# A change to a kernel

A Trainium2 kernel in raw Bass. Each change is traced through the code before it is run; then its result is given, and at the end why.

## The inputs

From the reference program:

~~~python
D_MODEL = 1024
BATCH = 1
SEQ = 512
DEPTH = 2
DEC_BATCH = 1
DEC_SEQ = 32
PAST_LEN = 1024
CHUNK = 64
N_EVEN = (DEPTH + 1) // 2
N_ODD = DEPTH // 2
D_A = D_MODEL // 2
D_B = D_MODEL // 2
CONV_A_WIDTH = 31
POOL_WINDOWS = (2, 4, 8, 16)
N_POOL_GROUPS = len(POOL_WINDOWS)
D_POOL_GROUP = D_B // N_POOL_GROUPS
POOL_BUF = max(POOL_WINDOWS) - 1
D_IN_EVEN = 2 * D_A + D_B
D_C = D_MODEL
CONV_C_WIDTH = 3
PEER_HEADS = 8
PEER_NKEYS = 128
PEER_EXPERTS = PEER_NKEYS * PEER_NKEYS
PEER_TOPK = 16
PEER_DQ = 256
PEER_DHALF = PEER_DQ // 2
PEER_BLOCK = 128
N_MOD = 6
EPS = 1e-6
kernel_name = 'hybrid_conv_pool_peer_stream_step'
~~~

The reference program's inputs, by name, type and shape:

~~~text
x_prompt: float32 [1, 512, 1024]
x_sample: float32 [1, 32, 1024]
state_conv_a: float32 [1, 1, 30, 512]
state_pool_b: float32 [1, 1, 15, 512]
state_conv_c: float32 [1, 1, 2, 1024]
c_prompt: float32 [1, 1024]
c_sample: float32 [1, 1024]
norm_mix_g: float32 [2, 1024]
norm_ffn_g: float32 [2, 1024]
w_ada: float32 [2, 1024, 6144]
b_ada: float32 [2, 6144]
w_in_even: float32 [1, 1024, 1536]
dw_a: float32 [1, 31, 512]
db_a: float32 [1, 512]
ln_a_g: float32 [1, 512]
ln_a_b: float32 [1, 512]
w_pool: float32 [1, 4, 128, 128]
pool_scale: float32 [1, 512]
w_out_even: float32 [1, 1024, 1024]
w_in_odd: float32 [1, 1024, 3072]
dw_c: float32 [1, 3, 1024]
w_out_odd: float32 [1, 1024, 1024]
peer_wq: float32 [2, 1024, 2048]
peer_k1: float32 [2, 8, 128, 128]
peer_k2: float32 [2, 8, 128, 128]
peer_u: float32 [2, 16384, 1024]
peer_v: float32 [2, 16384, 1024]
final_g: float32 [1024]
~~~

## The kernel

This version passes the check below. Parts that the changes do not touch are left out, as marked.

~~~python
from contextlib import ExitStack, contextmanager
import numpy as np
import concourse.bass as bass
from concourse import mybir
ALU = mybir.AluOpType
ACT = mybir.ActivationFunctionType
AX = mybir.AxisListType
F32 = mybir.dt.float32
F16 = mybir.dt.float16
U32 = mybir.dt.uint32
P = 128
D = 1024
KD = D // P
LAYERS = 2
NP_, NS_ = 512, 32
T = NP_ + NS_
HALF = T // 2
DA = 512
KA = DA // P
WA, WC = 31, 3
WINDOWS = (2, 4, 8, 16)
PB = max(WINDOWS) - 1
HEADS, NKEYS, TOPK = 8, 128, 16
# ... lines 24 to 28 left out
PAIRS = 4
U_SCALE, W_SCALE = 32.0, 16.0
# ... lines 31 to 35 left out
QBUF = 4
SAMPLE = 4
ROUTE = (SAMPLE, 0, 1, 2, 3)
SPAN = {SAMPLE: 4, 0: 7, 1: 7, 2: 6, 3: 6}
TILE_BATCHES = {t: (NS_ if t == SAMPLE else P) // BATCH for t in ROUTE}
NBATCH = sum(TILE_BATCHES.values())
ADA_SLOTS, IN_SLOTS, OUT_SLOTS, Q_SLOTS = 12, (3, 6), 2, 4
BEFORE = ((5, 4), (5 + GROUPS + 6, 4 + GROUPS + 6))
EARLY = 4
# ... lines 45 to 50 stand in the diff
FREE_FROM, LAST_FREE = 9, 14
CORNER = max(WINDOWS)
ODD_ORDER = (2, 3, 4, 5, 0, 1)
EA_PAD, EB_PAD, EC_PAD = WA - 1, PB, WC - 1
EA_W, EB_W, EC_W = T + 2 * EA_PAD, T + 2 * EB_PAD, T + 2 * EC_PAD
VECTORS = [("norm_mix_g", LAYERS * KD), ("norm_ffn_g", LAYERS * KD), ("b_ada", LAYERS * 6 * KD), ("db_a", KA),
           ("ln_a_g", KA), ("ln_a_b", KA), ("pool_scale", KA), ("final_g", KD), ("dw_a", KA * WA),
           ("dw_c", KD * WC), ("c", KD * 2)]
# ... lines 59 to 66 left out
    def at(self, ahead=0):
# ... lines 68 to 87 left out
class Walk:
    def __init__(self):
        self.use, self.act, self.dve = Count(), Count(), Count()
    def take(self, reader, n=1):
        self.use.n += n
        (self.act if reader == "act" else self.dve).n += n
        return self.use.n - 1
# ... lines 95 to 98 left out
def gate_steps(tile, i, j):
    if tile == SAMPLE:
        return range(j, j + 1) if i == SPAN[tile] - 1 else range(0)
    first = i - (SPAN[tile] - 2)
# ... lines 103 to 142 left out
def place(u):
    return u % (PAIRS - 1) if u < FIRST_USES else u % PAIRS
def ada_group(s):
    return (s % 2, s // 2, 2) if s < EARLY else (s // 4 + 1, s % 4, 4)
def rows_by(turn):
    return 2 * (turn + 1) if turn < 2 else 4 * turn
def ada_buffer(s):
    if s < EARLY:
        return FIRST_SLOTS.index(s), None
    i = s - EARLY
    if i in (2, 3):
        return 2 + i, None
    if i < FREE_FROM:
        return (0, 1, 4, 5)[i % 4], s - 4
    if i < LAST_FREE:
        return (0, 6, 4, 5)[i % 4], s - 4 if i > FREE_FROM else None
# ... lines 159 to 165 stand in the diff
    for l in range(LAYERS):
        if l == 0:
            use += FIRST_USES + 2
            act += POOL_AT - 1
        else:
            use += 4 * IN_SLOTS[l]
            act += KD
        done = use + 4 - act
        use += 4 * OUT_SLOTS + 1
        residual.append((done, use - act))
# ... lines 176 to 185 left out
def build(nc, xT, vectors, state_a, state_b, state_c, w_pool, keys, whole_w, split_w, U, V,
          out_y, out_ap, out_as, out_bp, out_bs, out_cp, out_cs, gates_dram, act_dram, x_dram):
    with ExitStack() as ctx:
        def sb(name, shape, dt=F32):
            return ctx.enter_context(nc.sbuf_tensor(name, shape, dt))
        def sem(name):
            return ctx.enter_context(nc.semaphore(name))
        X = sb("X", [P, KD, T])
        H = sb("H", [P, KD, T])
        ACCF = sb("ACC", [P, KD * T])
        ACC = ACCF[:, :].rearrange("p (k t) -> p k t", k=KD)
        Z16 = ACCF[:, :].bitcast(F16).rearrange("p (s k t) -> p s k t", s=2, k=KD)
        ring = sb("ring", [P, RING, SLOT])
        keyT = sb("keyT", [P, NQ, NKEYS])
        vec = sb("vec", [P, VEC_N])
        wpool = sb("wpool", [P, KA, P])
        ones = sb("ones", [P, P])
        ident = sb("ident", [P, P])
        iota = sb("iota", [P, TOPK])
        pairs = sb("pairs", [P, P, 2], F16)
        mod = sb("mod", [P, LAYERS, 6 * KD, 2])
        scale = sb("scale", [P, LAYERS, 2, KD, 2])
# ... lines 208 to 213 stand in the diff
            v = arena[:, at:at + n]
            if dt is not F32:
                v = v.bitcast(dt)
            names = "abcd"[:len(shape)]
            if len(shape) > 1:
                sizes = {k: s for k, s in zip(names, shape)}
                v = v.rearrange(f"p ({' '.join(names)}) -> p {' '.join(names)}", **sizes)
            return v
        def vecs(name):
            at, n = VEC_AT[name]
            return vec[:, at:at + n]
        early = keyT[:, :, :].rearrange("p c n -> p (c n)")
        mod_rows = early[:, 0:1024].rearrange("p (b n) -> p b n", b=2)
        cact = early[:, 1024:1328].rearrange("p (k m) -> p k m", k=KD)
        pick_row = early[:, 1328:1336]
        inv_count = early[:, 1336:1400].rearrange("p (g t) -> p g t", g=KA)
        corner = early[:, 1400:1464].rearrange("p (g t) -> p g t", g=KA)
        EA = part(0, KA, EA_W)
        EB = part(2416, KA, EB_W)
        CONV = part(4712, KA, EB_W)
        YC = part(7008, KA, T)
        SQ = part(9184, KA, T)
        SG = part(11360, 2, T)
# ... lines 237 to 242 stand in the diff
        S = part(0, 4, NQ, NKEYS)
        S5 = part(8192, 4, NKEYS)
        QT = part(8704, QBUF, T)
        ZT = part(8704 + QBUF * T, 4, NKEYS)
        QS = part(8704 + QBUF * T + 4 * NKEYS, NQ, NS_)
        V16 = arena[:, 14848:15872].rearrange("p (t h j k) -> p t h j k", t=4, h=HEADS, j=2)
        V5 = part(15872, 2, 2, TOPK)
        I16 = arena[:, 15936:16960].bitcast(U32).rearrange("p (t h j k) -> p t h j k", t=4, h=HEADS, j=2)
        I5 = part(16960, 2, 2, TOPK, dt=U32)
        CAND = part(0, HEADS, TOPK * TOPK)
        ZAP = part(2048, HEADS, TOPK * TOPK)
        PICK = part(4096, P, TOPK)
        PLACE = part(6144, 2, P, dt=U32)
        PLF = part(6400, 2, P)
# ... lines 257 to 260 left out
        GT = part(17280, P)
# ... lines 262 to 266 left out
        GG = small[:, 400:528].rearrange("p (h k) -> p h k", h=HEADS)
# ... lines 268 to 275 left out
        WT = part(13056, 2 * 4 * T).bitcast(F16).rearrange("p (g s j t) -> p g s j t", g=2, s=2, j=4)
        raw = [ring[:, i, :] for i in range(2)]
        parts = [ring[:, 2 + i, :].bitcast(F16).rearrange("p (s n) -> p s n", s=2) for i in range(2)]
        PS = ctx.enter_context(nc.psum_tensor("PS", [P, PAIRS, 1024], F32))
        vec_in, x_in, state_in, pool_in, keys_in = (sem(x) for x in "vec_in x_in state_in pool_in keys_in".split())
        mm_done = sem("mm_done")
        act_read = sem("act_read")
        dve_read = sem("dve_read")
        consts_made, pads_made, c_in = sem("consts_made"), sem("pads_made"), sem("c_in")
        ada_in = [sem(f"ada_in{i}") for i in range(7)]
        early_high, early_split = sem("early_high"), sem("early_split")
        rows_done, rows_read, turn_done, turn_read = (sem(x) for x in "rows_done rows_read turn_done turn_read".split())
        pooled, z_made, z_high = sem("pooled"), sem("z_made"), sem("z_high")
        c_sigmoid, cact_ready, mod_ready = sem("c_sigmoid"), sem("cact_ready"), sem("mod_ready")
        x_ready, sq_ready, std_ready, xn_ready, h_ready = (sem(x) for x in "x_ready sq_ready std_ready xn_ready h_ready".split())
        glu_ready, conv_ready, centered, ln_sig, z_ready = (
            sem(x) for x in "glu_ready conv_ready centered ln_sig z_ready".split())
        shifted, exped, gates_ready = sem("shifted"), sem("exped"), sem("gates_ready")
        hot_ready, keys_found = sem("hot_ready"), sem("keys_found")
        g_written = [sem(f"g_written{i}") for i in range(2)]
        raw_in = [sem(f"raw_in{i}") for i in range(2)]
        high_made = [sem(f"high_made{i}") for i in range(2)]
        split = [sem(f"split{i}") for i in range(2)]
        act_stored = [sem(f"act_stored{i}") for i in range(2)]
        act_in = [sem(f"act_in{i}") for i in range(2)]
        x_stored, x_back = sem("x_stored"), sem("x_back")
        hm_high, hm_split = sem("hm_high"), sem("hm_split")
# ... lines 303 to 308 stand in the diff
        mod_at = {"sh1": 0, "sc1": 1, "g1": 2, "sh2": 3, "sc2": 4, "g2": 5}
        CONSTS = 5
        COLS = (slice(0, HALF), slice(HALF, T))
        HALF_SEG = (((0, HALF, 0),), ((HALF, NP_, 0), (NP_, T, 1)))
        PIECES = tuple((h, a, b, s) for h in range(2) for a, b, s in HALF_SEG[h])
        PASSES = ((0, 0), (0, 1), (1, 0))
        def ps(u, n=T):
            return PS[:, place(u), 0:n]
# ... lines 317 to 322 left out
        def _(sp):
# ... lines 324 to 338 left out
            for l in range(LAYERS):
# ... lines 340 to 378 left out
                for h in range(2):
                    sp.wait_ge(dve_read, RESIDUAL[l][h])
# ... lines 381 to 423 left out
                sp.wait_ge(mm_done, U_USE[l] + U_USES)
# ... lines 425 to 453 left out
        def _(pe):
            w, wts, lanes = Walk(), Count(2), (Count(), Count())
            last = [None] * PAIRS
            ada_arrived = [0] * 7
            def begin(reader):
                pair = place(w.use.n)
                if last[pair] is not None:
                    who, value = last[pair]
                    pe.wait_ge(act_read if who == "act" else dve_read, value)
                u = w.take(reader)
                last[pair] = (reader, (w.act if reader == "act" else w.dve).at())
                return u
# ... lines 466 to 473 left out
            def project(u, i, h, ks, start, stop, ready=None):
                for k in ks:
                    if ready is not None:
                        ready(k)
                    for c in range(2):
                        at = k * 512 + (2 * i + c) % 4 * P
                        for n, (pw, ph) in enumerate(PASSES):
                            mm = pe.matmul(ps_halves(u)[:, c, :], parts[i // 2][:, pw, at:at + P], Z16[:, ph, k, COLS[h]],
                                           start=(start and n == 0 and k == ks[0]), stop=(stop and n == 2 and k == ks[-1]))
                return mm
            def chunk_part(u, l, lane, c, ks, ready=None):
                m = c % 4
                for k in ks:
                    if ready is not None:
                        ready(k)
                    for n, (pw, ph) in enumerate(PASSES):
                        for half in range(2):
                            mm = pe.matmul(ps_halves(u)[:, half, :], parts[lane][:, pw, k * 512 + m * P:k * 512 + (m + 1) * P],
                                           HM[l][:, ph, k, COLS[half]], start=(k == n == 0), stop=(k == KD - 1 and n == 2))
                return mm
            def project_chunk(l, lane, c):
                u = begin("act" if l == 0 or KD <= c < 2 * KD else "dve")
                chunk_part(u, l, lane, c, range(KD)).then_inc(mm_done, 1)
# ... lines 497 to 499 left out
            def column_sums(u, src, ks, chunks, semaphore, value, gap=0):
                for k in ks:
                    pe.wait_ge(semaphore, value + k)
                    for a, b, s in SEG:
                        mm = pe.matmul(ps(u)[:, a:b], ones[:, :], src[:, k, a + s * gap:b + s * gap],
                                       start=(k == 0), stop=(k == chunks - 1))
                return mm
            def half_sums(norm, h, u):
                chunks = KD if norm % 2 else 2
                for k in range(chunks):
                    if norm % 2 == 0:
                        pe.wait_ge(squares_added, norm + h + 1)
                    elif k % 2 == 0:
                        pe.wait_ge(half_sq, 4 * (2 * norm + h) + k // 2 + 1)
                    mm = pe.matmul(ps_halves(u)[:, 0, :], ones[:, :], H[:, k, COLS[h]], start=(k == 0), stop=(k == chunks - 1))
                mm.then_inc(mm_done, 1)
            def second_half(l):
                for i in range(4):
                    project(begin("dve"), i, 1, range(KD), True, True).then_inc(mm_done, 1)
                    if i == 0:
                        half_sums(2 * l, 0, begin("dve"))
            def ada_rows(s):
                b, r, n = ada_group(s)
                i, _ = ada_buffer(s)
                ada_arrived[i] += 1
                if r == 0 and b:
                    pe.wait_ge(rows_read, b)
                pe.wait_ge(ada_in[i], 16 * ada_arrived[i])
                for k in range(KD):
                    at = k % 4 * 32
                    mm = pe.matmul(PS[at:at + 32, PAIRS - 1, 0:512], cact[:, k, 6 - 2 * r:38 - 2 * r],
                                   ada_at[i][:, k * 512:(k + 1) * 512], start=(r == 0 and k < 4), stop=(r == n - 1 and k >= 4))
                mm.then_inc(rows_done, 1)
            def ada_turn(b):
                if b:
                    pe.wait_ge(turn_read, b)
                pe.wait_ge(rows_read, b + 1)
                for m in range(4):
# ... lines 538 to 549 stand in the diff
                    if i == 0:
                        pe.wait_ge(h_split, (2 * norm + h) * KD + k + 1)
                    for c in range(2):
                        at = k * 512 + (2 * i + c) * P
                        for n, (pw, ph) in enumerate(PASSES):
                            mm = pe.matmul(ps_halves(u)[:, c, :], parts[0][:, pw, at:at + P], of(ph, k),
                                           start=(k == n == 0), stop=(k == KD - 1 and n == 2))
                mm.then_inc(mm_done, 1)
            def first_slot(norm, of):
                split_ready(0)
                for i, h in ((0, 0), (1, 0), (0, 1), (1, 1)):
                    first_pair(norm, i, h, lambda ph, k: of(h, ph, k))
                    if (i, h) == (0, 0):
                        half_sums(norm, 1, begin("dve"))
            def queries(l):
# ... lines 565 to 568 left out
                for c in range(4, NQ):
# ... lines 570 to 572 left out
                    u = begin("act")
                    for k in range(KD):
                        for n, (pw, ph) in enumerate(PASSES):
                            for half in range(2):
                                mm = pe.matmul(ps_halves(u)[:, half, :], parts[lane][:, pw, k * 512 + c % 4 * P:k * 512 + (c % 4 + 1) * P],
                                               H16[:, k, half, ph, :], start=(k == n == 0), stop=(k == KD - 1 and n == 2))
                    mm.then_inc(mm_done, 1)
# ... lines 580 to 583 left out
            def scores(l, c):
                u = begin("act")
                pe.wait_ge(act_read, Q_ACT[l] + QUERY_AT[c] + 1)
                for t in range(4):
                    mm = pe.matmul(PS[:, place(u), t * P:(t + 1) * P], QT[:, c % QBUF, t * P:(t + 1) * P], keyT[:, c, :],
                                   start=True, stop=True)
                mm.then_inc(mm_done, 1)
            def sample_scores(l):
                u = begin("act")
                pe.wait_ge(act_read, Q_ACT[l] + QUERY_AT[NQ - 1] + 1)
                for x in range(4):
                    for g in range(4):
                        c, at = 4 * g + x, g * NS_
                        mm = pe.matmul(PS[at:at + NS_, place(u), x * NKEYS:(x + 1) * NKEYS], QS[:, c, :], keyT[:, c, :],
                                       start=True, stop=True)
                mm.then_inc(mm_done, 1)
            def u_block(lane, j):
                u = begin("act")
                for k in range(KD):
                    for n, (pu, ph) in enumerate(PASSES):
                        for half in range(2):
                            mm = pe.matmul(ps_halves(u)[:, half, :], parts[lane][:, pu, k * 512 + j * P:k * 512 + (j + 1) * P],
                                           H16[:, k, half, ph, :],
                                           start=(k == n == 0), stop=(k == KD - 1 and n == 2))
                mm.then_inc(mm_done, 1)
            def turn_picks(n, sample):
# ... lines 610 to 612 left out
                if sample:
                    for g in range(4):
# ... lines 615 to 618 left out
                        mm = pe.matmul(PS[at:at + NS_, place(u), 2 * P:2 * P + NS_], GG[:, 0:2, :].rearrange("p h k -> p (h k)"),
                                       ident[:, at:at + NS_], start=True, stop=True)
                else:
                    for j in range(2):
                        pe.transpose(ps(u)[:, j * P:(j + 1) * P], KEYS[:, j, :], ident[:, :])
                    mm = pe.transpose(ps(u)[:, 2 * P:3 * P], GG.rearrange("p h k -> p (h k)"), ident[:, :])
                mm.then_inc(mm_done, 1)
            def gate_step(buf, half):
                u = begin("act")
                for i in range(SUB):
                    b, e = 4 * half + i // 2, i % 2
                    for n in range(2):
                        mm = pe.matmul(ps(u, 1024)[:, i * P:(i + 1) * P], E2[:, buf, b, :, e], G1[:, buf, n, b, :, e],
                                       start=(n == 0), stop=(n == 1))
                mm.then_inc(mm_done, 1)
            def v_group(lane, grp):
                pe.wait_ge(split[lane], lanes[lane].at(1))
                for c in range(KD):
                    u = begin("dve")
                    for j in range(4):
                        if c == 0:
                            pe.wait_ge(w_ready, wts.at(j + 1))
                        for n, (pv, pw) in enumerate(PASSES):
                            for half in range(2):
                                mm = pe.matmul(ps_halves(u)[:, half, :], parts[lane][:, pv, j * D + c * P:j * D + (c + 1) * P],
                                               WT[:, grp, pw, j, half * HALF:(half + 1) * HALF],
                                               start=(j == n == 0), stop=(j == 3 and n == 2))
                    mm.then_inc(mm_done, 1)
                wts.n += 4
                lanes[lane].n += 1
            def last_v_group(l):
                split_ready(1)
                def pair(u, i, h):
                    for j in range(4):
                        if i == h == 0:
                            pe.wait_ge(w_ready, wts.at(j + 1))
                        for c in range(2):
                            at = j * D + (2 * i + c) * P
                            for n, (pv, pw) in enumerate(PASSES):
                                mm = pe.matmul(ps_halves(u)[:, c, :], parts[1][:, pv, at:at + P], WT[:, 1, pw, j, COLS[h]],
                                               start=(j == n == 0), stop=(j == 3 and n == 2))
                    mm.then_inc(mm_done, 1)
# ... lines 661 to 670 left out
            for l in range(LAYERS):
                if l == 0:
                    pe.wait_ge(consts_made, 1)
                    for _ in range(WARM):
                        pe.matmul(PS[:, PAIRS - 1, 0:P], ones[:, :], ones[:, :], start=True, stop=True)
                    pe.wait_ge(consts_made, CONSTS)
                    pe.wait_ge(cact_ready, 3)
                    column_sums(begin("dve"), H, range(KD), KD, sq_ready, 1).then_inc(mm_done, 1)
                    for s in FIRST_SLOTS[0:2]:
                        ada_rows(s)
                    ada_turn(0)
                    ada_rows(FIRST_SLOTS[2])
                    lead = [begin("act") for _ in LEAD[0:3]]
                    pe.wait_ge(early_split, 1)
                    chunk_part(lead[0], 0, 0, LEAD[0], range(KD // 2), lambda k: pe.wait_ge(hm_split, k + 1))
                    ada_rows(FIRST_SLOTS[3])
# ... lines 687 to 690 left out
                    for u, c in zip(lead, LEAD):
                        chunk_part(u, 0, 0, c, range(KD // 2, KD), lambda k: pe.wait_ge(hm_split, k + 1)).then_inc(mm_done, 1)
                    split_ready(1)
                    for c in LEAD[3:]:
                        project_chunk(0, 1, c)
                    for n, c in enumerate(BETWEEN):
                        ada_rows(EARLY + 2 * n)
                        ada_rows(EARLY + 2 * n + 1)
                        if c == 8:
                            split_ready(0)
# ... lines 701 to 725 stand in the diff
                    u2 = begin("dve")
                    project(u2, 2, 0, range(KA, KD), True, False)
                    u3 = begin("dve")
                    project(u3, 3, 0, range(KA, KD), True, False)
                    for i, u in enumerate((u0, u1, u2, u3)):
                        project(u, i, 0, range(KA), False, True, lambda k: pe.wait_ge(z_ready, k + 1)).then_inc(mm_done, 1)
                else:
                    first_slot(1, lambda h, ph, k: HM[1][:, ph, k, COLS[h]])
                    for i, slot in enumerate(ODD_ORDER):
# ... lines 735 to 738 left out
                    for i in range(4):
                        if i % 2 == 0:
                            split_ready(i // 2)
                        project(begin("dve"), i, 0, range(KD), True, True,
                                lambda k: pe.wait_ge(z_ready, KA + k + 1)).then_inc(mm_done, 1)
# ... lines 744 to 775 left out
        def _(act):
            w, lanes = Walk(), (Count(), Count())
            def next_use():
                act.wait_ge(mm_done, w.use.at(1))
                return w.take("act")
# ... lines 781 to 784 left out
            def root():
                w.take("dve")
                act.wait_ge(dve_read, w.dve.at())
# ... lines 788 to 790 left out
            def half_roots(norm, h):
                w.take("dve")
                act.wait_ge(dve_read, w.dve.at())
                act.activation(stat[:, 2, COLS[h]], stat[:, 0, COLS[h]], ACT.Abs_reciprocal_sqrt).then_inc(half_root, 1)
            def modulate_half(norm, h):
# ... lines 796 to 798 left out
                for k in range(KD):
                    act.wait_ge(half_xn, (2 * norm + h) * KD + k + 1)
                    for a, b, s in HALF_SEG[h]:
                        ins = act.activation(H[:, k, a:b], H[:, k, a:b], ACT.Identity,
                                             scale=scale[:, l, which, k, s:s + 1], bias=mod[:, l, sh + k, s:s + 1])
                    ins.then_inc(half_mod, 1)
            def high(lane, scale):
                lanes[lane].n += 1
                act.wait_ge(raw_in[lane], lanes[lane].at() * 16)
                act.wait_ge(mm_done, w.use.at())
                act.activation(parts[lane][:, 0, :], raw[lane], ACT.Copy, scale=scale).then_inc(high_made[lane], 1)
            def store_state(dst, src):
                act.dma_start(dst, src).then_inc(state_out, 16)
            act.dma_start(EA[:, :, EA_PAD + NP_:2 * EA_PAD + NP_], state_a).then_inc(state_in, 16)
# ... lines 813 to 816 left out
            act.activation(cact[:, :, 6:8], vecs("c").rearrange("p (k s) -> p k s", s=2), ACT.Sigmoid).then_inc(c_sigmoid, 1)
# ... lines 818 to 829 left out
            def take_chunk(c):
                u = next_use()
                g = c % 4
                if 4 <= c < 8:
                    if g >= 2:
                        act.wait_ge(glu_ready, g - 1)
                    act.activation(SG[:, g % 2, :].rearrange("p (b c) -> p b c", b=2), ps_halves(u), ACT.Sigmoid,
                                   scale=1.0 / U_SCALE).then_inc(act_read, 1)
                    return
                dst, pad = (EA, EA_PAD) if c < 4 else (EB, EB_PAD)
                for h, a, b, s in PIECES:
                    ins = act.activation(dst[:, g, a + pad * (1 + s):b + pad * (1 + s)], ps_piece(u, h, a, b), ACT.Copy,
                                         scale=1.0 / U_SCALE)
                ins.then_inc(act_read, 1)
            def take_pool(g):
                act.wait_ge(mm_done, w.use.at(1))
                u = w.take("dve")
                act.activation(Z16[:, 0, KA + g, :], ps(u), ACT.Identity, scale=vecs("pool_scale")[:, g:g + 1]).then_inc(z_high, 1)
            def z_part(k, n):
                act.wait_ge(z_made, n)
                act.copy(Z16[:, 0, k, :], YC[:, k, :]).then_inc(z_high, 1)
            for l in range(LAYERS):
                if l == 0:
# ... lines 853 to 858 left out
                    def modulate(ks):
                        for k in ks:
                            act.wait_ge(xn_ready, k + 1)
                            for a, b, s in SEG:
                                ins = act.activation(H[:, k, a:b], H[:, k, a:b], ACT.Identity,
                                                     scale=scale[:, 0, 0, k, s:s + 1], bias=mod[:, 0, k, s:s + 1])
                            ins.then_inc(h_ready, 1)
                    act.wait_ge(raw_in[0], 16)
                    act.activation(parts[0][:, 0, 0:SLOT // 2], raw[0][:, 0:SLOT // 2], ACT.Copy, scale=U_SCALE).then_inc(early_high, 1)
# ... lines 868 to 870 left out
                    act.activation(parts[0][:, 0, SLOT // 2:SLOT], raw[0][:, SLOT // 2:SLOT], ACT.Copy, scale=U_SCALE).then_inc(
# ... lines 872 to 878 left out
                if l == 0:
                    act.wait_ge(consts_made, CONSTS)
                    act.wait_ge(state_in, 32)
                    for c in LEAD:
                        take_chunk(c)
                    for n, c in enumerate(BETWEEN):
                        if n % 2:
                            take_rows(n // 2 + 2)
                        take_chunk(c)
                        if n % 2:
# ... lines 889 to 898 stand in the diff
                    high(1, 1.0)
                    act.wait_ge(glu_ready, KA)
                    store_state(out_ap, EA[:, :, NP_:NP_ + EA_PAD])
                    store_state(out_as, EA[:, :, EA_W - EA_PAD:EA_W])
                    act.wait_ge(act_read, w.act.at())
                    store_state(out_bp, EB[:, :, NP_:NP_ + EB_PAD])
                    store_state(out_bs, EB[:, :, EB_W - EB_PAD:EB_W])
                    w.take("dve")
                    squares(YC, SQ, KA, centered, 1)
                    root()
                    for k in range(KA):
                        act.wait_ge(xn_ready, KD + k + 1)
                        act.activation(SQ[:, k, :], YC[:, k, :], ACT.Sigmoid, bias=vecs("ln_a_b")[:, k:k + 1]).then_inc(ln_sig, 1)
# ... lines 912 to 914 left out
                else:
                    act.wait_ge(pads_made, 1)
                    act.wait_ge(c_in, 16)
                    def take_in_pair(i, h):
                        v = ps_halves(next_use())
                        for a, b, s in HALF_SEG[h]:
                            ins = act.activation(EC[:, 2 * i:2 * i + 2, a + EC_PAD * (1 + s):b + EC_PAD * (1 + s)],
                                                 v[:, :, a - h * HALF:b - h * HALF], ACT.Copy, scale=1.0 / (U_SCALE * U_SCALE))
# ... lines 923 to 939 left out
                    act.wait_ge(dve_read, w.dve.at())
                    store_state(out_cp, EC[:, :, NP_:NP_ + EC_PAD])
                    store_state(out_cs, EC[:, :, EC_W - EC_PAD:EC_W])
                    for c in range(KD):
                        w.take("dve")
                        act.wait_ge(dve_read, w.dve.at())
                        act.copy(Z16[:, 0, c, :], BG[:, c, :]).then_inc(z_high, 1)
                        if c % 4 == 3:
                            high(c // 4, 1.0)
                first = w.dve.n + 1
                w.take("dve", 5)
                for n, (i, h) in enumerate(((0, 0), (1, 0), (2, 0), (3, 0), (0, 1))):
                    act.wait_ge(dve_read, first + n)
                    square_pair(i, h)
                modulate_half(2 * l, 0)
                first = w.dve.n + 1
# ... lines 956 to 958 left out
                for i in range(1, 4):
                    act.wait_ge(dve_read, first + i - 1)
# ... lines 961 to 963 left out
                def take_pair(i, h):
# ... lines 965 to 967 left out
                    act.activation(QT[:, 2 * i:2 * i + 2, COLS[h]], ps_halves(u), ACT.Copy, scale=1.0 / U_SCALE).then_inc(act_read, 1)
# ... lines 969 to 979 left out
                for c in range(4, NQ):
                    u = next_use()
                    act.activation(QS[:, c, :], ps_halves(u)[:, 1, HALF - NS_:HALF], ACT.Copy, scale=1.0 / U_SCALE)
                    act.activation(QT[:, c % QBUF, :].rearrange("p (b c) -> p b c", b=2), ps_halves(u), ACT.Copy,
                                   scale=1.0 / U_SCALE).then_inc(act_read, 1)
# ... lines 985 to 991 left out
                def gelu(dst):
                    u = next_use()
                    act.activation(dst.rearrange("p (b c) -> p b c", b=2), ps_halves(u), ACT.Gelu_apprx_tanh,
                                   scale=1.0 / U_SCALE).then_inc(act_read, 1)
# ... lines 996 to 999 left out
                def take_picks(n):
# ... lines 1001 to 1003 left out
                    act.activation(GT, ps(u)[:, 2 * P:3 * P], ACT.Copy, scale=W_SCALE).then_inc(act_read, 1)
                def take_gates(n, half):
# ... lines 1006 to 1009 left out
                    act.copy(stage[:, n % 2, :, SUB * half:SUB * (half + 1), :],
                             ps(u, 1024).rearrange("p (t g e) -> p g t e", t=SUB, e=8)).then_inc(act_read, 1)
# ... lines 1012 to 1036 left out
                last = l + 1 == LAYERS
# ... lines 1038 to 1053 left out
        def _(pool):
# ... lines 1055 to 1060 left out
            pool.memset(ones[:, :], 1.0).then_inc(consts_made, 1)
# ... lines 1062 to 1073 left out
            pool.memset(EA[:, :, 0:EA_PAD], 0.0).then_inc(consts_made, 1)
# ... lines 1075 to 1084 left out
        def _(dve):
            w, step, lanes, wf = Walk(), Count(), (Count(), Count()), Count()
            carried = [0]
            def next_use():
                dve.wait_ge(mm_done, w.use.at(1))
                return w.take("dve")
            def link(ins):
                ins.then_inc(dve_step, 1)
# ... lines 1093 to 1099 left out
            def inverse_root(n, width):
                dve.tensor_scalar(stat[:, 0, :], ps(next_use()), 1.0 / width, EPS, ALU.mult, ALU.add).then_inc(dve_read, 1)
# ... lines 1102 to 1106 left out
            def half_inverse_root(norm, h):
                t, u = COLS[h], next_use()
                dve.tensor_scalar(stat[:, 0, t], ps_halves(u)[:, 0, :], 1.0 / D, EPS, ALU.mult, ALU.add).then_inc(dve_read, 1)
# ... lines 1110 to 1114 left out
            def half_norm(norm, h, dst):
                half_inverse_root(norm, h)
                t, made = COLS[h], (2 * norm + h) * KD
                for k in range(KD):
                    dve.tensor_tensor(H[:, k, t], X[:, k, t], stat[:, 2, t], ALU.mult).then_inc(half_xn, 1)
                if norm % 2 == 0:
                    dve.wait_ge(x_stored, 16 * (norm + h + 1))
                for k in range(KD):
# ... lines 1123 to 1125 left out
                    dve.tensor_tensor(dst(1, k), H[:, k, t], dst(0, k), ALU.subtract).then_inc(h_split, 1)
            def residual_pair(l, i, h):
# ... lines 1128 to 1134 left out
                ins.then_inc(dve_read, 1)
            def low(lane, scale):
                lanes[lane].n += 1
                dve.wait_ge(high_made[lane], lanes[lane].at())
                dve.scalar_tensor_tensor(out=parts[lane][:, 1, :], in0=raw[lane], scalar=scale, in1=parts[lane][:, 0, :],
                                         op0=ALU.mult, op1=ALU.subtract).then_inc(split[lane], 1)
# ... lines 1141 to 1144 left out
            dve.tensor_reduce(pick_row, ident[:, :].rearrange("p (g r) -> p r g", g=4)[:, 0:8, :], AX.X, ALU.add).then_inc(
# ... lines 1146 to 1148 left out
            dve.tensor_tensor(cact[:, :, 6:8], cact[:, :, 6:8], vecs("c").rearrange("p (k s) -> p k s", s=2),
                              ALU.mult).then_inc(cact_ready, 1)
# ... lines 1151 to 1171 left out
            for l in range(LAYERS):
                if l == 0:
# ... lines 1174 to 1178 left out
                    def first_mod(half):
# ... lines 1180 to 1185 left out
                        dve.tensor_tensor(sc, sc, gain, ALU.mult).then_inc(mod_ready, 1)
                    def norm_part(half):
                        for k in range(4 * half, 4 * half + 4):
                            dve.tensor_tensor(H[:, k, :], X[:, k, :], stat[:, 2, :], ALU.mult).then_inc(xn_ready, 1)
                    def split_part(half):
                        for k in range(4 * half, 4 * half + 4):
# ... lines 1192 to 1194 left out
                            dve.tensor_tensor(HM[0][:, 1, k, :], H[:, k, :], HM[0][:, 0, k, :], ALU.subtract).then_inc(hm_split, 1)
# ... lines 1196 to 1210 left out
                else:
                    first = w.act.n
# ... lines 1213 to 1216 left out
                if l == 0:
                    w.take("act", POOL_AT - 1)
                    def glu(c):
                        dve.wait_ge(act_read, max(CHUNK_AT[c], CHUNK_AT[4 + c]))
                        for a, b, s in SEG:
                            o = EA_PAD * (1 + s)
                            ins = dve.tensor_tensor(EA[:, c, a + o:b + o], EA[:, c, a + o:b + o], SG[:, c % 2, a:b], ALU.mult)
                        ins.then_inc(glu_ready, 1)
                    def pool_windows():
                        dve.wait_ge(act_read, CHUNK_AT[11])
                        src, have = EB[:, :, :], 1
                        for g in range(KA):
                            dst = PT[:, g % 2, :, :]
                            link(dve.tensor_tensor(dst[:, g:KA, 2 * have - 1:EB_W], src[:, g:KA, 2 * have - 1:EB_W],
                                                   src[:, g:KA, have - 1:EB_W - have], ALU.add))
                            src, have = dst, 2 * have
                        at = slice(EB_PAD, EB_PAD + CORNER)
                        for e in range(2):
                            ins = dve.tensor_tensor(corner[:, e:KA:2, :], PT[:, e, e:KA:2, at], inv_count[:, e:KA:2, :], ALU.mult)
                        link(ins)
                        for g, wnd in enumerate(WINDOWS):
                            own = PT[:, g % 2, g, EB_PAD:EB_W]
                            ins = dve.scalar_tensor_tensor(out=own, in0=own, scalar=1.0 / wnd, in1=EB[:, g, EB_PAD:EB_W],
                                                           op0=ALU.mult, op1=ALU.subtract)
                        link(ins)
                        for e in range(2):
                            ins = dve.tensor_tensor(PT[:, e, e:KA:2, at], corner[:, e:KA:2, :], EB[:, e:KA:2, at], ALU.subtract)
# ... lines 1244 to 1286 stand in the diff
                            ins = dve.scalar_tensor_tensor(out=YC[:, k, a:b], in0=ps(u)[:, a:b], scalar=-1.0 / DA,
                                                           in1=CONV[:, k, a + s * EA_PAD:b + s * EA_PAD],
                                                           op0=ALU.mult, op1=ALU.add)
                        ins.then_inc(centered, 1)
                    dve.wait_ge(centered, KA)
                    dve.tensor_copy(carrier[:, 3:4], ps(u, 1)).then_inc(dve_read, 1)
                    low(1, 1.0)
                    inverse_root(2, DA)
                    for k in range(KA):
                        dve.scalar_tensor_tensor(out=YC[:, k, :], in0=YC[:, k, :], scalar=vecs("ln_a_g")[:, k:k + 1],
                                                 in1=stat[:, 2, :], op0=ALU.mult, op1=ALU.mult).then_inc(xn_ready, 1)
                    for k in range(KA):
                        dve.wait_ge(ln_sig, k + 1)
                        dve.scalar_tensor_tensor(out=YC[:, k, :], in0=YC[:, k, :], scalar=vecs("ln_a_b")[:, k:k + 1],
                                                 in1=SQ[:, k, :], op0=ALU.add, op1=ALU.mult).then_inc(z_made, 1)
                    for k in range(KA):
                        dve.wait_ge(z_high, KA + k + 1)
                        dve.tensor_tensor(Z16[:, 1, k, :], YC[:, k, :], Z16[:, 0, k, :], ALU.subtract).then_inc(z_ready, 1)
                    rest_of_mod()
                else:
                    w.take("act", KD - 1)
                    wide = T + EC_PAD
                    for c in range(KD):
                        dve.wait_ge(act_read, first + (4 if c < 4 else c + 1))
                        u = next_use()
                        for h, a, b, s in PIECES:
                            o = EC_PAD * (1 + s)
                            ins = dve.tensor_tensor(EC[:, c, a + o:b + o], ps_piece(u, h, a, b), EC[:, c, a + o:b + o], ALU.mult)
                        ins.then_inc(dve_read, 1)
                        dve.wait_ge(dve_read, w.dve.at())
                        dve.wait_ge(pads_made, 1)
                        dve.wait_ge(c_in, 16)
                        for i in range(WC):
                            tap = vecs("dw_c")[:, c * WC + i:c * WC + i + 1]
# ... lines 1321 to 1327 left out
                    def z_low(c):
                        dve.wait_ge(z_high, KD + c + 1)
                        dve.tensor_tensor(Z16[:, 1, c, :], BG[:, c, :], Z16[:, 0, c, :], ALU.subtract).then_inc(z_ready, 1)
                    for c in range(KD):
# ... lines 1332 to 1336 left out
                        ins.then_inc(dve_read, 1)
# ... lines 1338 to 1343 left out
                def add_squares(i, h):
                    dve.wait_ge(half_sq, 4 * (4 * l + h) + i + 1)
                    first = H[:, 0:2, COLS[h]]
# ... lines 1347 to 1359 left out
                dve.wait_ge(dve_read, w.dve.at() - 1)
# ... lines 1361 to 1369 left out
                dve.wait_ge(dve_read, w.dve.at())
# ... lines 1371 to 1409 left out
                def places(index, n):
# ... lines 1411 to 1413 left out
                    dve.tensor_tensor(GG[:, 0:n, :], C8[:, 0:n, :], C8[:, 0:n, 0:1].to_broadcast([P, n, TOPK]),
                                      ALU.subtract).then_inc(shifted, 1)
# ... lines 1416 to 1430 left out
                def normalize(tile, n):
# ... lines 1432 to 1434 left out
                    dve.tensor_tensor(GG[:, 0:n, :], GG[:, 0:n, :], RZ[:, 0:n].unsqueeze(2).to_broadcast([P, n, TOPK]),
                                      ALU.mult).then_inc(gates_ready, 1)
                def hot(tile, b):
                    n = FIRST_BATCH[tile] + b
                    if n >= 2:
                        before = [(t, n - 2 - FIRST_BATCH[t]) for t in ROUTE if 0 <= n - 2 - FIRST_BATCH[t] < TILE_BATCHES[t]][0]
                        dve.wait_ge(mm_done, u_base + GATE_AT[before[0], 2 * before[1] + 1] + 1)
# ... lines 1442 to 1447 left out
                    one.then_inc(dve_step, 1)
                    step.n += 1
                    dve.tensor_tensor(E2[:, buf, :, :, :], row, of(IT[:, 1, :]), ALU.is_equal)
                    dve.wait_ge(dve_step, step.at())
                    dve.tensor_tensor(G1[:, buf, 0, :, :, :], G1[:, buf, 1, :, :, :], of(GS[:, 0, :]), ALU.mult)
                    dve.tensor_tensor(G1[:, buf, 1, :, :, :], G1[:, buf, 1, :, :, :], of(GS[:, 1, :]), ALU.mult).then_inc(hot_ready, 1)
# ... lines 1454 to 1486 left out
                def weigh(a, gate, grp, j):
                    wf.n += 1
                    dve.tensor_tensor(a, a, gate, ALU.mult).then_inc(wf_ready, 1)
# ... lines 1490 to 1492 left out
                    dve.tensor_tensor(WT[:, grp, 1, j, :], a, WT[:, grp, 0, j, :], ALU.subtract).then_inc(w_ready, 1)
                def add(c):
                    dve.wait_ge(dve_read, w.dve.at(1 - KD))
                    u = next_use()
                    acc = ACC[:, c, :].rearrange("p (b c) -> p b c", b=2)
                    dve.tensor_tensor(acc, ps_halves(u), acc, ALU.add).then_inc(dve_read, 1)
                def add_and_prepare(body, lane):
                    done = w.use.at()
                    for c in range(KD):
# ... lines 1502 to 1504 left out
                        if c in (1, 3, 5, 6):
                            j = (1, 3, 5, 6).index(c)
                            if j == 0:
                                dve.wait_ge(act_in[lane], act_turn(body, lane))
                                dve.wait_ge(g_in, (body + (1 - lane)) * 16 + 16 * (l * BODIES + 1))
                                dve.wait_ge(mm_done, done)
# ... lines 1511 to 1539 left out
                last = l + 1 == LAYERS
# ... lines 1541 to 1627 left out
~~~

## The check

Each version is built for the chip and then run in the instruction-level simulator with its race detector on. The run must end, and the outputs must be finite and agree with the reference within bounds. A version can fail by a data race, a semaphore race, a deadlock, NaN or inf, wrong values, a read of memory that it has not written, or a refusal by the build. The simulator fills memory that was never written with NaN and refuses most reads of bytes that still belong to an earlier tile.

## Change 1, to the kernel above

~~~diff
--- before.py
+++ after.py
@@ -45,6 +45,7 @@
 FIRST_SLOTS = (0, 2, 1, 3)
 TURNS = 2 * ADA_SLOTS // 4 + 1
 SOLO = 7
+TAPS_PE = 16
 WARM = 18
 LEAD = (0, 1, 2, 4, 5)
 BETWEEN = (3, 6, 7, 8, 9, 10, 11)
@@ -159,7 +160,7 @@
     return (4, 0)[i % 2], s - (4, 3, 2, 2, 2, 2)[i - LAST_FREE]
 CHUNK_AT = {c: 1 + n for n, c in enumerate(LEAD + BETWEEN)}
 POOL_AT = 1 + len(CHUNK_AT)
-FIRST_USES = POOL_AT + KA
+FIRST_USES = POOL_AT + KA + 1
 def _schedule():
     use = act = 0
     residual, q_act, u_use, u_act = [], [], [], []
@@ -208,6 +209,7 @@
         stat = sb("stat", [P, 3, T])
         carrier = sb("carrier", [P, 4])
         arena = sb("arena", [P, 18176])
+        taps_home = sb("taps", [P, 2 * P])
         def part(at, *shape, dt=F32):
             n = int(np.prod(shape))
             assert at + n <= 18176, at + n
@@ -237,6 +239,8 @@
         PT = part(12448, 2, KA, EB_W)
         ada_at = [part(7008, SLOT), part(12448, SLOT), ring[:, 1, :], ring[:, 3, :],
                   H[:, :, :].rearrange("p k t -> p (k t)")[:, 0:SLOT], ring[:, 1, :], ring[:, 0, :]]
+        taps = [home[:, i * P:(i + 1) * P] for home, n in (
+            (part(17040, 8 * P), 8), (early[:, 1464:1464 + 4 * P], 4), (part(11104, 2 * P), 2), (taps_home, 2)) for i in range(n)]
         BG = part(0, KD, T)
         EC = part(4352, KD, EC_W)
         YO = part(13120, KD, EC_W)
@@ -303,6 +307,7 @@
         h_high, h_split, wf_ready, w_high = sem("h_high"), sem("h_split"), sem("wf_ready"), sem("w_high")
         half_sq, half_root, half_xn, half_mod = (sem(x) for x in "half_sq half_root half_xn half_mod".split())
         squares_added = sem("squares_added")
+        taps_made = sem("taps_made")
         g_in, w_ready, acc_zero = sem("g_in"), sem("w_ready"), sem("acc_zero")
         dve_step, pool_step, y_ready, y_out, state_out = (sem(x) for x in "dve_step pool_step y_ready y_out state_out".split())
         SEG = ((0, NP_, 0), (NP_, T, 1))
@@ -538,12 +543,18 @@
                     mm = pe.matmul(PS[:, PAIRS - 1, 512 + 8 * m:520 + 8 * m], mod_rows[:, b % 2, m * P:(m + 1) * P], pick_row,
                                    start=True, stop=True)
                 mm.then_inc(turn_done, 1)
-            def pool_branch(g):
-                u = begin("dve")
+            def pool_branch(g, u):
                 for a, b, s in SEG:
                     o = EB_PAD * (1 + s)
                     mm = pe.matmul(ps(u)[:, a:b], wpool[:, g, :], PT[:, g % 2, g, a + o:b + o], start=True, stop=True)
                 mm.then_inc(mm_done, 1)
+            def conv_taps(u, first, last):
+                for i in range(first, last):
+                    for a, b, s in SEG:
+                        o = s * EA_PAD + i
+                        mm = pe.matmul(ps(u)[:, a:b], taps[i], EA[:, KA - 1, a + o:b + o],
+                                       start=(i == 0), stop=(i == TAPS_PE - 1))
+                return mm
             def first_pair(norm, i, h, of):
                 u = begin("act")
                 for k in range(KD):
@@ -701,25 +712,40 @@
                         project_chunk(0, c // 4 % 2, c)
                         if n % 2:
                             ada_turn(n // 2 + 2)
-                    for s in range(EARLY + 2 * len(BETWEEN), 20):
-                        ada_rows(s)
+                    ada_rows(18)
+                    p0, p1, u_conv = (begin("dve") for _ in range(3))
+                    pe.wait_ge(taps_made, TAPS_PE)
+                    pe.wait_ge(glu_ready, KA)
+                    conv_taps(u_conv, 0, 8)
+                    ada_rows(19)
+                    conv_taps(u_conv, 8, 11)
                     ada_rows(20)
                     ada_turn(5)
                     pe.wait_ge(pool_in, 16)
                     pe.wait_ge(pooled, 1)
-                    for g in range(KA - 1):
-                        pool_branch(g)
+                    pool_branch(0, p0)
+                    pool_branch(1, p1)
                     ada_rows(21)
-                    pool_branch(KA - 1)
+                    conv_taps(u_conv, 11, TAPS_PE).then_inc(mm_done, 1)
+                    pool_branch(2, begin("dve"))
+                    pool_branch(3, begin("dve"))
                     ada_rows(22)
                     ada_rows(23)
                     ada_turn(6)
                     u_sum, u_sq, u0, u1 = (begin("dve") for _ in range(4))
-                    column_sums(u_sum, CONV, range(KA), KA, conv_ready, 1, EA_PAD).then_inc(mm_done, 1)
+                    for n, k in enumerate((0, 1, 3, 2)):
+                        if k == 3:
+                            pe.wait_ge(dve_read, 4)
+                        else:
+                            pe.wait_ge(conv_ready, k + 1)
+                        for a, b, s in SEG:
+                            mm = pe.matmul(ps(u_sum)[:, a:b], ones[:, :], CONV[:, k, a + s * EA_PAD:b + s * EA_PAD],
+                                           start=(n == 0), stop=(n == KA - 1))
+                    mm.then_inc(mm_done, 1)
                     column_sums(u_sq, SQ, range(KA), KA, sq_ready, KD + 1).then_inc(mm_done, 1)
                     pe.wait_ge(turn_read, TURNS)
                     split_ready(0)
-                    pe.wait_ge(dve_read, 1 + KA)
+                    pe.wait_ge(dve_read, 2 + KA)
                     project(u0, 0, 0, range(KA, KD), True, False)
                     project(u1, 1, 0, range(KA, KD), True, False)
                     split_ready(1)
@@ -889,10 +915,18 @@
                             take_turn(n // 2 + 2)
                         if c == 3:
                             high(0, U_SCALE)
+                        if c in (6, 7):
+                            for i in range(8 * (c - 6), 8 * (c - 6) + 8):
+                                at = (KA - 1) * WA + i
+                                act.activation(taps[i], ident[:, :], ACT.Identity,
+                                               scale=vecs("dw_a")[:, at:at + 1]).then_inc(taps_made, 1)
                     take_rows(5)
                     high(0, 1.0)
                     take_turn(5)
-                    for g in range(KA):
+                    for g in range(2):
+                        take_pool(g)
+                    w.take("dve")
+                    for g in range(2, KA):
                         take_pool(g)
                     take_rows(6)
                     take_turn(6)
@@ -1244,43 +1278,62 @@
                         ins.then_inc(pooled, 1)
                     wide = T + EA_PAD
                     done = [0] * KA
-                    def conv_tap(c, i):
-                        if i == 0:
-                            glu(c)
+                    def conv_tap(c, i, first=0):
+                        tap = vecs("dw_a")[:, c * WA + i:c * WA + i + 1]
+                        if i == first:
                             dve.wait_ge(glu_ready, c + 1)
-                        tap = vecs("dw_a")[:, c * WA + i:c * WA + i + 1]
-                        if i == 0:
-                            ins = dve.tensor_scalar(CONV[:, c, :], EA[:, c, 0:wide], tap, vecs("db_a")[:, c:c + 1],
+                            ins = dve.tensor_scalar(CONV[:, c, :], EA[:, c, i:i + wide], tap, vecs("db_a")[:, c:c + 1],
                                                     ALU.mult, ALU.add)
                         else:
                             dve.wait_ge(dve_step, done[c])
                             ins = dve.scalar_tensor_tensor(out=CONV[:, c, :], in0=EA[:, c, i:i + wide], scalar=tap,
                                                            in1=CONV[:, c, :], op0=ALU.mult, op1=ALU.add)
-                        if i < WA - 1:
+                        if i < WA - 1 or c == KA - 1:
                             ins.then_inc(dve_step, 1)
                             step.n += 1
                             done[c] = step.n
                         else:
                             ins.then_inc(conv_ready, 1)
-                    for n in range(2 * WA + SOLO):
-                        if n < 2 * WA:
-                            conv_tap(2 * (n // WA), n % WA)
-                        if n >= SOLO:
-                            conv_tap(2 * ((n - SOLO) // WA) + 1, (n - SOLO) % WA)
+                    def join():
+                        u = next_use()
+                        dve.wait_ge(dve_step, done[KA - 1])
+                        for a, b, s in SEG:
+                            at = CONV[:, KA - 1, a + s * EA_PAD:b + s * EA_PAD]
+                            ins = dve.tensor_tensor(at, ps(u)[:, a:b], at, ALU.add)
+                        ins.then_inc(dve_read, 1)
+                    def pool_low(g):
+                        dve.wait_ge(z_high, g + 1)
+                        u = next_use()
+                        dve.scalar_tensor_tensor(out=Z16[:, 1, KA + g, :], in0=ps(u), scalar=vecs("pool_scale")[:, g:g + 1],
+                                                 in1=Z16[:, 0, KA + g, :], op0=ALU.mult, op1=ALU.subtract).then_inc(dve_read, 1)
+                    short = WA - TAPS_PE
+                    for n in range(2 * WA):
+                        if n % WA == 0:
+                            glu(2 * (n // WA))
+                        conv_tap(2 * (n // WA), n % WA)
+                        if n == SOLO:
+                            glu(1)
+                        if n == SOLO + WA:
+                            glu(3)
+                        if SOLO <= n < SOLO + WA:
+                            conv_tap(1, n - SOLO)
+                        elif SOLO + WA <= n < SOLO + WA + short:
+                            conv_tap(3, n - SOLO - short, TAPS_PE)
                         if n == 12:
                             low(0, U_SCALE)
-                        if n == 50:
+                        if n == 46:
                             pool_windows()
-                        if n in (54, 58):
-                            for g in range(KA - 1) if n == 54 else (KA - 1,):
-                                dve.wait_ge(z_high, g + 1)
-                                u = next_use()
-                                dve.scalar_tensor_tensor(out=Z16[:, 1, KA + g, :], in0=ps(u), scalar=vecs("pool_scale")[:, g:g + 1],
-                                                         in1=Z16[:, 0, KA + g, :], op0=ALU.mult, op1=ALU.subtract).then_inc(
-                                                             dve_read, 1)
+                        if n == 54:
+                            pool_low(0)
+                            pool_low(1)
                         if n == 56:
                             low(0, 1.0)
-                    dve.wait_ge(conv_ready, KA)
+                        if n == 58:
+                            join()
+                            pool_low(2)
+                        if n == 60:
+                            pool_low(3)
+                    dve.wait_ge(conv_ready, KA - 1)
                     u = next_use()
                     for k in range(KA):
                         for a, b, s in SEG:
~~~

### Trace

**Step 1. Hunks.**
- `TAPS_PE = 16` is new. `FIRST_USES = POOL_AT + KA + 1` shifts `place(u)` and `_schedule`.
- `taps_home` adds 256 floats. `taps` takes arena 17040, `early` 1464, arena 11104 and `taps_home`.
- `taps_made` is a new semaphore.
- PE: `pool_branch(g, u)` and `conv_taps`, accumulating in `u_conv`'s PSUM pair. Use order changes, column sums run 0, 1, 3, 2, and the wait becomes `dve_read` 2 + KA.
- ACT writes 16 diagonal tiles, and a `w.take("dve")` splits the pools 2 + 2.
- DVE: chunk 3 starts at tap 16. `join`, `pool_low`, moved `glu` calls, `pool_windows` at 46, and `conv_ready` KA - 1.

**Step 2. Space.** The `sb` calls in view, in bytes per partition, with RING = 4 as the four ring views suggest: X, H, ACC 52224; ring 65536; keyT 8192; vec 316·4 = 1264; wpool 2048; ones and ident 1024; iota and pairs 576; mod and scale 1024; stat 6528; carrier 16; arena 72704. The sum is 211136, and with the new 1024 it is 212160. The Trainium skill's SBUF page gives about 208 KiB usable, roughly 212,800 bytes. It fits by about 650 bytes. The `sb` list from X to `arena` is printed, so `small` would be a view; its defining line is left out.

**Step 3. Do the tap homes overlap live data?**
- PT spans 12448 + 2·4·574 = 17040, so 17040..18064 begins where PT ends and stays under 18176.
- `ada_at[0]` is 7008..11104 with a slot of 8·512 = 4096, so 11104..11360 begins where it ends. SG starts at 11360.
- That piece is the tail of SQ chunk 3 (10816..11360). ACT's `squares(YC, SQ, KA, centered, 1)` writes it after `centered`, which needs `u_sum`'s mm_done, issued on PE after all conv taps. The tensor-engine page states that matmuls complete in program order, so taps 12 and 13 have been read.
- `early` 1464..1976 follows `corner` and ends inside keyT's 2048. The key load's wait is left out. It must already follow `ada_turn(6)`, which reads `mod_rows` there, and that comes after the last conv tap on PE.

8 + 4 + 2 + 2 = 16 tiles.

**Step 4. Who writes the taps before PE reads them?** ACT at `if c in (6, 7)`: i = 0..7, then 8..15, each `then_inc(taps_made, 1)`. PE has `pe.wait_ge(taps_made, TAPS_PE)`. ACT waited on `consts_made` CONSTS before the chunk loop. Column (KA-1)·WA + i = 93 + i is chunk 3, tap i. The scale is a [P,1] pointer, legal on ACT. Diagonal weights give out = tap·EA.

**Step 5. Arithmetic of the split.** `conv_taps` reads EA column t + 30s + i. CONV's column t + 30s takes EA column t + 30s + i as well, so they agree. On DVE, `elif` runs n = 38..52 with index n - 7 - 15, so 16..30. `first` = 16 takes the bias once and reads 16..590, within 604. PE covers 0..15, so no tap is missing or doubled. In the tap range `conv_tap(1, n - SOLO)` runs n = 7..37.

**Step 6. glu order.** Calls come at n = 0 (0), 7 (1), 31 (2) and 38 (3), each before that chunk's first tap. ACT's chunk 6 needs `glu_ready` 1 and chunk 7 needs 2, both met by n = 7. PE's `glu_ready` KA also carries the EA pads: ACT waited on `state_in` before any chunk, and `glu` waits on `act_read`.

**Step 7. Uses and PSUM pairs.** POOL_AT = 13, FIRST_USES = 18. p0 = 13 (pair 1), p1 = 14 (2), u_conv = 15 (0), pool 2 = 16 (1), pool 3 = 17 (2), u_sum = 18 (18 % 4 = 2), u_sq = 19 (3), u0 = 20 (0), u1 = 21 (1). Chunks are uses 1..12, so `begin` for 13..15 waits for act_read 10..12. Pool 2 waits for dve_read 2, pool 3 for 3, u0 for 4, u1 for 5. mm_done follows in the same order: pool 0, pool 1, conv, pool 2, pool 3 give 14..18, and DVE takes them in that order (n = 54, 54, 58, 58, 60). ACT skips one between pools 1 and 2.

The conv accumulates in pair 0, while `ada_rows` uses pair 3 and the pools pairs 1 and 2. The two SEG pieces fall in separate banks, so no `start` clears another group's bits.

**Step 8. Is pair 3 free when u_sq writes it?** Formerly u_sq was 18 % 4 = 2, and u0, in pair 3, came after `pe.wait_ge(turn_read, TURNS)`. Now u_sq writes pair 3, columns 0:544, before that wait, and `last[3]` is None. Turn output sits at 512..544 of the same pair.
- Rows: `ada_turn(6)` waited for `rows_read` 7, so bank 0 has been read.
- Turn: ACT calls `take_turn(6)` (body left out) before `squares`. PE's first u_sq matmul waits for `sq_ready` KD + 1, which ACT raises from `squares`.
- ScalarE is strict FIFO per the PSUM page, so a square finishing follows the turn read, provided ACT makes that read, as the call's place implies. The squares also wait on `centered`, a round trip through PE and DVE later. The chunk code leans on the same order: three `PIECES` reads, one increment on the last.

PE therefore reaches u_sq after the turn read, and the later turn_read wait is only redundant.

**Step 9. Counts.** dve_read: opening sum 1, pools 2 and 3, join 4, pools 5 and 6. So `wait_ge(dve_read, 4)` for k = 3 is join, and 2 + KA = 6 is the last pool. conv_ready: chunk 0 at n = 30, chunk 1 at 37, chunk 2 at 61. PE waits 1 and 2, then 3 for k = 2, matching the order 0, 1, 3, 2. `start=(n == 0)` and `stop=(n == 3)` fit. Chunk 3 never increments it, and DVE waits for 3. `_schedule` adds FIRST_USES + 2 with 12 ACT uses, so RESIDUAL grows by one like dve_read. SP's other waits are mostly left out.

**Step 10. join.** It waits for `dve_step` at `done[3]`, set at n = 52, with one PSUM and one SBUF input. Its result is read after mm_done 19, which PE reaches past dve_read 4, so DVE's own read is ordered.

**Step 11. Can the waits form a cycle?** PE stalls at `glu_ready` 4 until DVE n = 38. Before that DVE needs chunks 0..7 and `low(0, U_SCALE)` at 12, fed by ACT's `high` at c = 3. `pool_windows` at 46 needs act_read 12, issued before the stall. DVE n = 54 needs ACT's `take_pool(0)`, behind `take_rows(5)` and `take_turn(5)`, both fed by PE after the conv part. Join at 58 needs taps 11..15, behind `ada_rows(21)` and its load alone. `pool_branch(2)` needs dve_read 2 from n = 54. u_sum's `begin` waits for dve_read 6 at n = 60, and pool 3 was issued earlier. No cycle appears.

**Step 12. Weighing.** Nothing traced fails. The riskiest access is u_sq in pair 3 before the turn_read wait, closed by `column_sums(u_sq, SQ, range(KA), KA, sq_ready, KD + 1)` with ACT's order. The remaining doubt is in SP's unprinted waits and the thin SBUF margin. The forecast is a pass.

Verdict before the run: it passes the check (chance of passing: 83 in 100).

### Result

The version passed the check. It also gave the right result on a Trainium2 chip.

## Why change 1 passed

A near version failed with a data race:

~~~text
RaceCondition: Single-core race (core 0)
READ(arena) without proper synchronization with prior op WRITE(arena) which is DVE instruction #141, but this READ is only synchronized with DVE instructions through #122.
Prior Instruction I-24716 : DVE TensorTensor wait:S[dve_step]>=94 out=[dt.float32@arena_set+15321:[[18176, 128], [574, 3], [1, 571]]] in=[dt.float32@arena_set+13025:[[18176, 128], [574, 3], [1, 571]], dt.float32@arena_set+13023:[[18176, 128], [574, 3], [1, 571]]] op=AluOpType.add  update:S[dve_step]++1
[cut]
~~~

From that version to this one:

~~~diff
--- before.py
+++ after.py
@@ -241,5 +241,5 @@
                   H[:, :, :].rearrange("p k t -> p (k t)")[:, 0:SLOT], ring[:, 1, :], ring[:, 0, :]]
         taps = [home[:, i * P:(i + 1) * P] for home, n in (
-            (part(17032, 8 * P), 8), (early[:, 1464:1464 + 4 * P], 4), (part(11104, 2 * P), 2), (taps_home, 2)) for i in range(n)]
+            (part(17040, 8 * P), 8), (early[:, 1464:1464 + 4 * P], 4), (part(11104, 2 * P), 2), (taps_home, 2)) for i in range(n)]
         BG = part(0, KD, T)
         EC = part(4352, KD, EC_W)
~~~

The place that could most easily break is the home of `taps[0..7]`, set directly behind a buffer that DVE still writes while PE reads the taps. `PT = part(12448, 2, KA, EB_W)` ends at 12448 + 2·4·574 = 17040. `part(17040, 8 * P)` starts exactly there and ends at 18064, inside 18176.

The near version had `part(17032, 8 * P)`, so the first 8 columns of `taps[0]` were the last 8 of `PT[1, 3]`. The write in its message starts at 15321 = 12448 + 2296 + 574 + 3. This is the g = 1 step of `pool_windows`, writing 3 rows of 571 columns, and its last element is 15321 + 1148 + 570 = 17039. It covers 17032..17039.

The reader is not named. Likely it is PE's `conv_taps(u_conv, 0, 8)`. PE waits there for `taps_made` and `glu_ready` KA, met by `glu(3)` at n = 38, while `pool_windows` runs at n = 46; its first wait on `pool_windows` is `pooled`, after those taps. Nothing orders that DVE write with the tap read.

The rule comes from the code's offsets and the message: unordered accesses by two engines, at least one of them a write, need disjoint bytes. Starting at 17040 makes them disjoint, so no wait is needed.

The trace in hindsight. The forecast was right. Step 3 decided it: "PT spans 12448 + 2·4·574 = 17040, so 17040..18064 begins where PT ends" is the boundary that the near version crossed by 8 floats. Step 12 nevertheless ranked pair 3 as the riskiest access. Steps 5, 7 and 9 recount correctly: taps 16..30 at n = 38..52, uses 13..21 in pairs 1, 2, 0, 1, 2, 2, 3, 0, 1, and `dve_read` 4 and 6.

Step 3 (the key load), Step 8 (`take_turn`), Step 9 (SP's waits) and Step 2 (RING, `small`) rested partly on left-out lines. The pass settles these for the simulator, and the chip run gave the right result.

To carry over. When a change carves new tiles out of a shared arena by numeric offset, compute the end of each neighbouring view from its shape and compare it with the new start; where they overlap, look for a wait ordering the two engines.
